# A change to a kernel

A Trainium2 kernel in raw Bass. Each change is traced through the code before it is run; then its result is given, and at the end why.

## The inputs

From the reference program:

~~~python
D_MODEL = 1024
BATCH = 1
SEQ = 512
DEPTH = 2
CTX_LEN = 256
GRID_W = 64
N_EVEN = (DEPTH + 1) // 2
N_ODD = DEPTH // 2
EPS = 1e-6
D_FOURIER = D_MODEL // 2
N_FOURIER_GROUPS = 4
FOURIER_GROUP_DIM = D_FOURIER // N_FOURIER_GROUPS
D_HYENA = D_MODEL // 2
HYENA_EMB_DIM = 33
HYENA_BANDS = (HYENA_EMB_DIM - 1) // 2
HYENA_FILTER_WIDTH = 64
HYENA_TARGET = 1e-2
HYENA_FAST_DECAY_PCT = 0.3
HYENA_SLOW_DECAY_PCT = 1.5
HYENA_MIN_DECAY = math.log(HYENA_TARGET) / HYENA_FAST_DECAY_PCT
HYENA_MAX_DECAY = math.log(HYENA_TARGET) / HYENA_SLOW_DECAY_PCT
MLA_HEADS = 16
Q_LORA_RANK = 256
KV_LORA_RANK = 128
QK_NOPE_DIM = 64
QK_ROPE_DIM = 32
V_HEAD_DIM = 64
QK_HEAD_DIM = QK_NOPE_DIM + QK_ROPE_DIM
ROPE_THETA = 10000.0
Q_BLOCK = 128
D_FF = 2816
N_MEM = 256
DA_HEADS = 4
DA_HEAD_DIM = 64
DA_V_DIM = 2 * DA_HEAD_DIM
DA_WIDTH = DA_HEADS * DA_V_DIM
HG_HEADS = 4
HG_DK = 128
HG_DV = 128
HG_WIDTH = HG_HEADS * HG_DV
HG_CHUNK = 64
HG_MIN_FORGET = 1e-20
MX_HEADS = 4
CONV_W = 3
def setup_inputs(seed=0):
    out = dict(first_inputs(seed))
    for name, value in second_inputs(seed + 1).items():
        if name != "x":
            out[name + "_2"] = value
    return out
def setup_inputs(seed=0):
    import zlib
    import numpy as np
    out = dict(_drawn_inputs(seed))
    spreads = {}
    factors = {'ctx': 3.252,
     'norm1': 7.996,
     'norm2': 33.733,
     'b_mod': 3.244,
     'ffn_conv_b': 64.0,
     'hy_conv_b': 8.0,
     'hy_filt_b1': 8.0,
     'hy_filt_b2': 8.0,
     'hy_filt_b3': 8.0,
     'hy_freq': 8.0,
     'mla_q_a_norm': 63.108,
     'mla_kv_a_norm': 64.0,
     'mla_q_norm': 58.258,
     'mla_k_norm': 64.0,
     'da_lambda_2': 3.129,
     'da_norm_g_2': 33.149,
     'hg_lb_fwd_2': 8.0,
     'hg_lb_bwd_2': 8.0,
     'hg_norm_g_2': 29.293,
     'conv_b_2': 6.651,
     'mem_2': 4.727,
     'w_mem_kv_2': 4.661}
    for name, (base, spread) in spreads.items():
        noise = np.random.default_rng([zlib.crc32(name.encode()), seed]).standard_normal(out[name].shape)
        drawn = base * np.exp(spread * noise) if base else spread * noise
        out[name] = __import__('jax').numpy.asarray(drawn.astype(out[name].dtype))
    for name, factor in factors.items():
        out[name] = (out[name] * factor).astype(out[name].dtype)
    return out
~~~

## The kernel

This version passes the check below. Parts that the changes do not touch are left out, as marked.

~~~python
import math
from contextlib import ExitStack
from functools import partial
import numpy as np
import concourse.bass as bass
from concourse import mybir
ALU = mybir.AluOpType
ACT = mybir.ActivationFunctionType
AX = mybir.AxisListType.X
F32 = mybir.dt.float32
F32R = mybir.dt.float32r
I32 = mybir.dt.int32
U8 = mybir.dt.uint8
D = 1024
S = 512
SC = 256
DFF = 2816
FT = DFF // 128
EPS = 1e-6
# ... lines 20 to 22 left out
SPLITS = 3
SLOT = 1024
NT = 8
ARENA = 27200
PCOLS = {}
# ... lines 28 to 34 left out
    PCOLS[_n] = _at
    _at += _w
NP = _at
ROWS = {"mla_q_norm": 0, "mla_k_norm": 96, "da_norm_g_2": 192, "hg_norm_g_2": 448, "da_lambda_2": 704}
# ... lines 39 to 43 left out
    def up(self, *key):
        self.n += 1
        if key:
            assert Steps.counted or key not in self.value, key
            self.value[key] = self.n
        return self.sem, 1
    def at(self, *key):
        if not Steps.counted:
            return self.sem, self.value.get(key, 0)
        return self.sem, self.value[key]
    def now(self):
        return self.sem, self.n
    def mark(self, *key):
        self.value[key] = self.n
# ... lines 58 to 73 left out
    def take(self, *key):
        b = next(x for x in self.turn if x not in self.kept)
        self.turn.remove(b)
        self.turn.append(b)
        self.former[key], self.holder[b] = self.holder[b], key
        self.place[key] = b
        return b
    def emptied(self, key, steps, *name):
        up = steps.up(*name)
        self.empty[key] = (steps.sem, steps.n)
        return up
    def free(self, *key):
        before = self.former[key]
        if before is None:
            return None, 0
        return self.empty[before] if Steps.counted else (None, 0)
# ... lines 90 to 97 left out
    def wait_ge(self, sem, value):
        if value > self.met.get(id(sem), 0):
            self.met[id(sem)] = value
            self.e.wait_ge(sem, value)
# ... lines 102 to 111 left out
        self.reciprocal, self.memset, self.copy_predicated = e.reciprocal, e.memset, e.copy_predicated
# ... lines 113 to 116 left out
        self.copy, self.activation, self.mul = e.copy, e.activation, e.mul
# ... lines 118 to 128 left out
    def raw(self, src, n, parts=128):
        if self.n == len(self.order):
            self.order.append((src, parts, n))
        self.n += 1
        return self.n - 1
# ... lines 134 to 138 left out
    def next(self):
        self.p += 1
        self.ask(self.p + SPLITS)
        return self.p - 1
    def here(self, name):
        at = self.beside.setdefault(self.n, [])
        if name not in at:
            at.append(name)
    def ap(self, r):
        src, parts, n = self.order[r]
        return self.tile[0:parts, r % SLOTS, 0:n]
    def landed(self, r):
        return self.sems[r % SLOTS], 16 * (r // SLOTS + 1)
    def frees(self, r, steps, *name):
        up = steps.up(*name)
        self.freed[r] = (steps.sem, steps.n)
        return up
# ... lines 156 to 159 left out
        self.key, self.units = key, units
        self.last, self.kt = units[-1][0], units[-1][2]
class Linear:
    def __init__(self, ring, name):
        self.ring, self.name, self.groups = ring, name, []
    def group(self, key, srcs):
        units = []
        for src, n, k0, k1 in srcs:
            units.append((len(self.ring.splits), k0, k1))
            self.ring.splits.append((src, n))
        self.groups.append(Group(key, units))
        return self
    def rows(self, src, n0, n1, kt, per=8, k0=0, kind="n"):
        for n in range(n0, n1):
            self.group((kind, n) if kind != "n" else n,
                       [(src[n][:, (k0 + a) * 128:(k0 + min(a + per, kt)) * 128], (min(a + per, kt) - a) * 128,
                         a, min(a + per, kt)) for a in range(0, kt, per)])
        return self
def last_of(gen):
    for _ in gen:
        pass
def program(nc, dr, out):
    ctx = ExitStack()
    with ctx:
        def sb(name, shape, dt=F32):
            return ctx.enter_context(nc.sbuf_tensor(name, shape, dt))
        def sem(name):
            return ctx.enter_context(nc.semaphore(name))
        X = sb("X", [128, 8, S])
        CX = sb("CX", [128, 8, SC])
        ringt = sb("ring", [128, SLOTS, SLOT])
        pv = sb("pv", [128, NP])
# ... lines 192 to 198 stand in the diff
        masks = sb("masks", [128, 5 * 128], U8)
        T = sb("T", [128, NT, 512])
        WH = sb("WH", [128, SPLITS, SLOT], F32R)
        WL = sb("WL", [128, SPLITS, SLOT], F32R)
# ... lines 203 to 206 left out
        HX = nc.alloc_sbuf_tensor_at("HX", [128, 8, 2, S], F32R, offset=base + 4 * 12288)
        HC = nc.alloc_sbuf_tensor_at("HC", [128, 8, 2, SC], F32R, offset=base + 4 * 20480)
        PS = [ctx.enter_context(nc.psum_tensor(f"ps{i}", [128, 512], F32)) for i in range(8)]
        bank = Banks()
        ring = Ring(ringt, [sem(f"ring{i}_landed") for i in range(SLOTS)])
# ... lines 212 to 215 left out
        split, mod, nm, lin, filt, four = (works[x] for x in ("split", "mod", "norm", "lin", "filt", "four"))
        hy, fw, mla, att, trn, da, mem, hg, st0 = (works[x] for x in ("hyena", "ffn", "mla", "att", "turn", "da", "mem",
                                                                     "hgrn", "start"))
# ... lines 219 to 221 left out
        def ps(*key):
            return PS[bank.place[key]]
        def col(name, i, parts=128):
            return pv[0:parts, PCOLS[name] + i:PCOLS[name] + i + 1]
        def buf(off, *dims):
            n = 1
            for d in dims:
                n *= d
            assert off + n <= ARENA, (off, n)
            a = AR[:, off:off + n]
            if len(dims) == 2:
                a = a.rearrange("p (a b) -> p a b", a=dims[0])
            elif len(dims) == 3:
                a = a.rearrange("p (a b c) -> p a b c", a=dims[0], b=dims[1])
            return a
# ... lines 237 to 240 left out
        halves = (hx, hc)
# ... lines 242 to 244 left out
        def ffn_plan(name, wname, dname, i, nst):
# ... lines 246 to 250 left out
            for p in range(len(sizes)):
# ... lines 252 to 254 left out
                L.rows(down, 0, 8, sizes[p], per=6, k0=L.bounds[p], kind=p)
                L.down_last.append(L.groups[-1].last)
            return L
# ... lines 258 to 264 stand in the diff
        for l_ in range(2):
            t_ = Linear(ring, f"tok{l_}")
# ... lines 267 to 321 left out
        def linear_pe(pe, L, ins, beside=None, groups=None, front=0):
# ... lines 323 to 351 left out
        def token_pe(pe, L, g, ready, beside=None):
            bs = [bank.take(L.name, g.key, t) for t in range(4)]
            for p, k0, k1 in g.units:
                assert ring.next() == p
                pe.wait_ge(*split.g.at("low", p))
                for k in range(k0, k1):
# ... lines 358 to 362 left out
                    for t in range(4):
                        tt = slice(t * 128, t * 128 + 128)
                        if k == 0:
                            pe.wait_ge(*bank.free(L.name, g.key, t))
                        pe.matmul(PS[bs[t]][:, :], xh[:, tt], high, k == 0, False)
                        pe.matmul(PS[bs[t]][:, :], xh[:, tt], low, False, False)
                        m = pe.matmul(PS[bs[t]][:, :], xl[:, tt], high, False, k == 7)
# ... lines 370 to 398 stand in the diff
                yield
# ... lines 400 to 427 stand in the diff
                d = sm[:, 80 + 8 * s:88 + 8 * s]
# ... lines 429 to 449 stand in the diff
                    act.wait_ge(*nm.v.at("first", name, k - 4 if k > 4 else 1))
                act.activation(T[:, 2 + k % 4 if k else r, 0:N], src(k), ACT.Square).then_inc(*nm.a.up("square", name, k))
        def first_sums_v(dve, name, N, r):
            dve.wait_ge(*nm.a.at("square", name, 0))
# ... lines 454 to 463 left out
        def total_pe(pe, name, acc, N, last, done, bname="sum"):
# ... lines 465 to 478 left out
                pool.tensor_copy(T[:, acc, 0:N], src).then_inc(*nm.g.up("add", name, k))
            else:
                pool.wait_ge(*nm.g.at("add", name, k - 1))
                pool.tensor_tensor(T[:, acc, 0:N], T[:, acc, 0:N], src, ALU.add).then_inc(*nm.g.up("add", name, k))
        def root_v(dve, name, N, DD, r, eps):
            dve.wait_ge(*nm.pe.at("total", name))
            dve.tensor_scalar(T[:, r, 0:N], ps("sum", name)[:, 0:N], 1.0 / DD, eps, ALU.mult,
                              ALU.add).then_inc(*bank.emptied(("sum", name), nm.v, "ms", name))
        def root_a(act, name, N, r):
            act.wait_ge(*nm.v.at("ms", name))
            act.activation(T[:, r, 0:N], T[:, r, 0:N], ACT.Sqrt).then_inc(*nm.a.up("root", name))
        def inverse_v(dve, name, N, r):
            dve.wait_ge(*nm.a.at("root", name))
            dve.reciprocal(T[:, r, 0:N], T[:, r, 0:N]).then_inc(*nm.v.up("inverse", name))
# ... lines 493 to 495 left out
        def mod_streams(name, i, part, gains):
            res = []
            for s in range(2):
                res.append(Stream(name + "xc"[s], lambda k, s=s: xs[s][:, k, :], (S, SC)[s],
                                  lambda k, s=s: sm[:, 80 + 8 * s + k:81 + 8 * s + k],
                                  lambda k, s=s: mods[i][:, part * 8 + k, s:s + 1], halves[s], r=s))
            return res
# ... lines 503 to 508 left out
        def parts_v(dve, name, sts, inplace=False):
# ... lines 510 to 534 left out
        def parts_a(act, name, sts, inplace=False):
# ... lines 536 to 550 left out
        def parts_g(pool, name, sts):
            for j, (k, s) in enumerate(part_items(sts)):
                if in_pool(sts, k, s, False):
                    hi, lo = sts[s].parts(k)
                    pool.wait_ge(*nm.a.at("high", name, j))
                    pool.tensor_tensor(lo, part_d(sts, j, k, s, False), hi,
                                       ALU.subtract).then_inc(*nm.g.up("low", name, j))
        def parts_done(name, sts, s, inplace=False):
            return lambda k: [(nm.g if in_pool(sts, k, s, inplace) else nm.v).at("low", name, k * len(sts) + s)]
        def roots_v(dve, sts):
            for q in sts:
# ... lines 562 to 573 stand in the diff
            if n >= 2:
                act.wait_ge(*nm.g.at("add", q.name + "2", n - 2))
            act.activation(T[:, 4 + n % 2, :], X[:, n, :], ACT.Square).then_inc(*nm.a.up("square", q.name, n))
# ... lines 577 to 584 left out
            mean = ps("mean", q.name)[:, :]
# ... lines 586 to 590 left out
            dve.scalar_tensor_tensor(T[:, 0, :], ps("sum", q.name + "2")[:, :], 1.0 / D, T[:, 2, :], ALU.mult,
                                     ALU.subtract).then_inc(*bank.emptied(("sum", q.name + "2"), nm.v))
            dve.wait_ge(*nm.v.now())
            dve.tensor_scalar(T[:, 0, :], T[:, 0, :], 0.0, LN_EPS, ALU.max, ALU.add).then_inc(*nm.v.up("ms", q.name))
# ... lines 595 to 597 left out
            act.mul(T[:, 1, :], ps("mean", q.name)[:, :], 1.0 / D).then_inc(*nm.a.up("mean", q.name))
# ... lines 599 to 971 left out
            eng.tensor_tensor(a, a, b, ALU.add).then_inc(*steps.up("half", i))
# ... lines 973 to 1015 left out
        def idft_a(act, s):
            L = LEN[s][0]
            act.wait_ge(*hy.v.at("rn"))
            for c in range(4):
                act.wait_ge(*hy.pe.at("idft", s, c))
                act.wait_ge(*hy.pe.at("dft", 1 + s, 3, 0))
                act.activation(last_tile(s, c).rearrange("p (t e) -> p e t", e=2),
                               ps("idft", s, c)[:, 0:L].rearrange("p (e t) -> p e t", e=2), ACT.Identity,
                               scale=rn[:, s, c:c + 1]).then_inc(*bank.emptied(("idft", s, c), hy.a, "last", s, c))
        def idft_v(dve, s):
            for c in range(4):
                t = last_tile(s, c)
                dve.wait_ge(*hy.a.at("last", s, c))
                dve.scalar_tensor_tensor(t, fbuf(O_VV, c, s), col("hy_bias", c), t, ALU.mult, ALU.add).then_inc(*hy.v.up())
                dve.wait_ge(*hy.v.now())
                dve.tensor_tensor(fbuf(O_X0, c, s), t, fbuf(O_X0, c, s), ALU.mult).then_inc(*hy.v.up("out", s, c))
        TILES = ((0, 0), (0, 1), (0, 2), (0, 3), (1, 0), (1, 1))
        def mixer_pe(pe, side):
# ... lines 1034 to 1040 stand in the diff
            next(side)
# ... lines 1042 to 1046 left out
            for i in range(3):
# ... lines 1048 to 1051 left out
                dft_pe(pe, i, 1, r)
# ... lines 1053 to 1059 stand in the diff
            for s in range(2):
                for kt in range(0, LEN[s][1], 2):
                    dve.wait_ge(*hy.pe.at("ut", s, kt))
# ... lines 1063 to 1069 stand in the diff
            next(side)
# ... lines 1071 to 1075 left out
            for i in range(3):
                dft_v(dve, i, 0)
                if i < 2:
                    next(side)
# ... lines 1080 to 1088 stand in the diff
            for s in range(2):
                for kt in range(1, LEN[s][1], 2):
# ... lines 1091 to 1097 stand in the diff
            next(side)
# ... lines 1099 to 1108 left out
            high_a(act, 1, range(4))
# ... lines 1110 to 1116 stand in the diff
            for s, kt in TILES:
# ... lines 1118 to 1132 left out
        def out_ready(s):
            return lambda k: [(trn.g if k < 4 else trn.v).at("low", k, s)]
# ... lines 1135 to 1140 stand in the diff
                    high_a(act, s, [k])
# ... lines 1142 to 1150 left out
                    dve.tensor_tensor(lo, y_of(k, s), hi, ALU.subtract).then_inc(*trn.v.up("low", k, s))
# ... lines 1152 to 1158 left out
                    pool.tensor_tensor(lo, y_of(k, s), hi, ALU.subtract).then_inc(*trn.g.up("low", k, s))
# ... lines 1160 to 1277 left out
        aq = buf(0, 2, 512)
        ckv = buf(1024, 768)
        kpe = buf(1792, 6, 32)
        qtok = buf(1984, 4, 384)
        ktok = buf(3520, 6, 384)
# ... lines 1283 to 1285 left out
        KT = [buf(9408, 4, 768), buf(16192, 4, 768)]
        VT = [buf(5824, 6, 256), CX[:, :, :].rearrange("p a b -> p (a b)")[:, 0:1536].rearrange("p (a b) -> p a b", a=6)]
        O1 = buf(20480, 4, 1024)
        Pb = buf(24576, 2, 768)
        scr = buf(26112, 768)
# ... lines 1291 to 1368 stand in the diff
            if extra != 1.0:
                dve.wait_ge(*W.v.now())
                dve.tensor_scalar(stat[:, 0:n], stat[:, 0:n], extra, None, ALU.mult).then_inc(*W.v.up())
            dve.wait_ge(*W.v.now())
            dve.tensor_tensor(x3, x3, stat[:, 0:n].unsqueeze(2).to_broadcast([128, n, w]), ALU.mult).then_inc(*W.v.up())
            dve.wait_ge(*W.v.now())
            dve.tensor_tensor(x3, x3, gain_row.unsqueeze(1).to_broadcast([128, n, w]), ALU.mult).then_inc(
                *W.v.up("normed", *name))
# ... lines 1377 to 1397 left out
        def turns(h):
            return [(qtok, range(4), lambda g: QT[g][0:96, h, :]),
# ... lines 1400 to 1406 stand in the diff
                b = bank.take("q", n, t)
                pe.wait_ge(*bank.free("q", n, t))
# ... lines 1409 to 1446 left out
        def heads_a(act, n):
            for t in range(4):
                act.wait_ge(*mla.pe.at("q", n, t))
                if n:
                    act.wait_ge(*mla.pe.at("turn", n - 1, 3, 2))
                act.copy(qtok[:, t, :], ps("q", n, t)[:, 0:384]).then_inc(*bank.emptied(("q", n, t), mla.a))
            yield
# ... lines 1454 to 1465 stand in the diff
                yield
                yield
                if x in (1, 4):
                    yield
            for h in range(4):
                heads_evict(act, act.copy, mla.a, n, h, 1)
                yield
            mla.a.mark("made", n)
        def heads_v(dve, n):
            yield
            dve.wait_ge(*mla.v.at("kpe"))
            for t in range(6):
                if n:
                    dve.wait_ge(*mla.pe.at("turn", n - 1, 3, 2))
                dve.tensor_copy(ktok[:, t, :].rearrange("p (h c) -> p h c", h=4)[:, :, 64:96],
                                kpe[:, t, :].unsqueeze(1).to_broadcast([128, 4, 32])).then_inc(*mla.v.up())
            yield
            q3 = qtok.rearrange("p t (h c) -> p (t h) c", h=4)
# ... lines 1484 to 1497 stand in the diff
# ... lines 1498 to 1584 left out
        def heads_attention(n):
            g = n % 2
            return Attention(n, lambda i: QT[g][0:96, i // 4, (i % 4) * 128:(i % 4) * 128 + 128],
                             lambda i: [KT[g][0:96, i // 4, 0:512], KT[g][0:96, i // 4, 512:768]],
                             lambda i, j: VT[g][:, j, (i // 4) * 64:(i // 4) * 64 + 64], SCALE,
                             lambda i: O1[:, i % 4, (4 * n + i // 4) * 64:(4 * n + i // 4) * 64 + 64], 64, Pb, PT,
# ... lines 1591 to 1598 stand in the diff
                for t in range(18):
                    for stage in range(3):
# ... lines 1601 to 1610 stand in the diff
                    scores_pe(pe, A, i)
                elif stage == 1:
# ... lines 1613 to 1619 stand in the diff
                    exp_v(dve, A, i)
                elif stage == 1:
# ... lines 1622 to 1635 stand in the diff
                pe.wait_ge(*bank.free("o", k))
                pe.wait_ge(*att.v.at("out", 3, 15))
                for t in range(4):
                    m = pe.transpose(PS[b][:, t * 128:t * 128 + 128], O1[:, t, k * 128:k * 128 + 128], ident[:, :])
# ... lines 1640 to 1645 stand in the diff
                act.copy(hx(k)[0], ps("o", k)[:, :]).then_inc(*trn.a.up("o", k))
# ... lines 1647 to 1872 left out
        def da_norm_v(dve, l):
            lam_init = 0.8 - 0.6 * math.exp(-0.3 * l)
            g0 = ROWS["da_norm_g_2"] + 128 * l
# ... lines 1876 to 1882 stand in the diff
                head_norm_a(act, da, ("d", l, h), 4, sm[:, 176:180])
# ... lines 1884 to 1889 left out
        rst = buf(26624, 512)
# ... lines 1891 to 2139 left out
        def recurrence(equal, level, far, out, finish):
# ... lines 2141 to 2154 left out
            for e in ends:
                last_of(e)
        def finish_v(dve, l, h):
# ... lines 2158 to 2164 stand in the diff
        def finish_a(act, l, h):
# ... lines 2166 to 2217 left out
        def tensor(pe):
# ... lines 2219 to 2227 left out
            last_of(side)
# ... lines 2229 to 2240 stand in the diff
            mla_out_pe(pe)
            sts = mod_streams("n3", 1, 3, "norm2")[0:1]
# ... lines 2243 to 2245 left out
            for l in range(2):
                ready = parts_done(ins_of[l].name, [ins_of[l]], 0, True)
# ... lines 2248 to 2260 left out
                ln_pe(pe, ln_2[l], lin.v.at("res", L_ffb[l].name, L_ffb[l].groups[-1].key, 0))
# ... lines 2262 to 2268 stand in the diff
            sts = mod_streams("n0", 0, 0, "norm1")
# ... lines 2270 to 2273 left out
            scales_v(dve, 0, "norm1", 1)
            parts_v(dve, "n0", sts)
# ... lines 2276 to 2294 stand in the diff
                tok_v(dve, l)
# ... lines 2296 to 2312 left out
        def scalar(act):
# ... lines 2314 to 2330 left out
            last_of(side)
            parts_a(act, "n0", sts)
# ... lines 2333 to 2348 stand in the diff
# ... lines 2349 to 2394 left out
        def sync(sp):
# ... lines 2396 to 2400 left out
            for r in range(len(ring.order) + 1):
                for name in ring.beside.get(r, ()):
                    if name == "inputs":
                        sp.dma_start(rows[:, :], dr["rows"]).then_inc(*lds["rows"])
                        sp.dma_start(sm[:, 64:68].bitcast(I32), dr["pos"]).then_inc(*lds["pos"])
                        sp.dma_start(sm[:, 68:76], dr["invf2"]).then_inc(*lds["invf"])
# ... lines 2407 to 2413 stand in the diff
                        sp.dma_start(CX[:, :, :], dr["memT"]).then_inc(*lds["mem0"])
                    else:
                        sp.wait_ge(*hg.pe.at("out", 0, 3))
                        sp.wait_ge(*hg.v.at("mix", 0, 3))
                        sp.dma_start(CX[:, :, :], dr["memT"]).then_inc(*lds["mem1"])
                if r < len(ring.order):
                    src, parts, n = ring.order[r]
# ... lines 2421 to 2470 left out
        tt = pos / np.float32(L - 1)
# ... lines 2472 to 2514 left out
        K, N = w.shape[-2:]
# ... lines 2516 to 2519 left out
        K, N = w.shape[-2:]
# ... lines 2521 to 2532 left out
    arr["rows"] = _np.tile(_np.concatenate([a[n].reshape(-1) for n in ROWS])[None, :], (128, 1))
# ... lines 2534 to 2551 left out
    arr["mla_w_a"] = tiled(a["mla_w_in"][0][:, :384])
    arr["mla_w_kpe"] = tiled(a["mla_w_in"][0][:, 384:416], 32)[0]
# ... lines 2554 to 2566 left out
    arrays, dr = {}, {}
# ... lines 2568 to 2570 left out
        dr[name] = nc.dram_tensor(f"in_{name}", v.shape, _mybir.dt.from_np(v.dtype), kind="ExternalInput").ap()
# ... lines 2572 to 2576 left out
~~~

## The check

Each version is built for the chip and then run in the instruction-level simulator with its race detector on. The run must end, and the outputs must be finite and agree with the reference within bounds. A version can fail by a data race, a semaphore race, a deadlock, NaN or inf, wrong values, a read of memory that it has not written, or a refusal by the build. The simulator fills memory that was never written with NaN and refuses most reads of bytes that still belong to an earlier tile.

## Change 1, to the kernel above

~~~diff
--- before.py
+++ after.py
@@ -192,7 +192,7 @@
         rows = sb("rows", [128, NROW])
         mods = [sb("mod0", [128, 48, 2]), sb("mod1", [128, 48, 2])]
         cs = sb("cs", [128, 8, 32])
-        pick = sb("pick", [128, 2])
+        pick = sb("pick", [128, 32])
         sm = sb("sm", [128, 256])
         ident = sb("ident", [128, 128])
         ones = sb("ones", [128, 128])
@@ -258,7 +258,7 @@
         L_in = Linear(ring, "fh_in").rows(dr["fh_w_in"], 0, 16, 8)
         L_out = Linear(ring, "fh_out").rows(dr["fh_w_out"], 0, 8, 8)
         L_ffn0 = ffn_plan("ffn0", "ffn_w_up", "ffn_w_down", 0, 2)
-        L_a = Linear(ring, "mla_a").rows(dr["mla_w_a"], 0, 3, 8).group("kpe", [(dr["mla_w_kpe"], 256, 0, 8)])
+        L_a = Linear(ring, "mla_a").rows(dr["mla_w_a"], 0, 3, 8)
         L_o = Linear(ring, "mla_o").rows(dr["mla_w_o"], 0, 8, 8)
         L_ffn1 = ffn_plan("ffn1", "ffn_w_up", "ffn_w_down", 1, 1)
         L_tok, L_mq, L_hg, L_hv, L_mix, L_ffb = [], [], [], [], [], []
@@ -370,29 +370,50 @@
                 m.then_inc(*split.pe.up("used", p))
                 if beside is not None:
                     next(beside, None)
+        PLACE = {c: i for i, c in enumerate((*range(0, 10), 12, 13, 14, 15, 10, 11, *range(16, 24)))}
+        def row_of(c):
+            return T[:, 6 + PLACE[c] % 2, :]
+        def rows_pe(pe, c):
+            b = bank.take("mod", c)
+            pe.wait_ge(*bank.free("mod", c))
+            for q in range(4):
+                r = ring.raw(dr["w_mod"][c // 12][c % 12][q], 1024)
+                pe.wait_ge(*ring.landed(r))
+                for j in range(2):
+                    k = 2 * q + j
+                    o = PS[b][32 * (k % 4):32 * (k % 4) + 32, :]
+                    m = pe.matmul(o, cs[:, k, :], ring.ap(r)[:, j * 512:j * 512 + 512], k < 4, k >= 4)
+                m.then_inc(*ring.frees(r, mod.pe, "row", c, q))
+        def turned_pe(pe, c, b, at):
+            pe.wait_ge(*mod.a.at("row", c))
+            for j in range(4):
+                o = PS[b][:, at + 2 * j:at + 2 * j + 2]
+                m = pe.matmul(o, row_of(c)[:, j * 128:j * 128 + 128], pick[:, 0:2], True, True)
+            m.then_inc(*mod.pe.up("turned", c))
+        def row_a(act, c):
+            act.wait_ge(*mod.pe.at("row", c, 3))
+            i = PLACE[c]
+            if i >= 2:
+                act.wait_ge(*mod.pe.at("turned", next(x for x in PLACE if PLACE[x] == i - 2)))
+            act.copy(row_of(c), ps("mod", c)[:, :]).then_inc(*bank.emptied(("mod", c), mod.a, "row", c))
+        def added_v(dve, key, c, n):
+            i, f = c // 12, c % 12
+            at = PCOLS["b_mod"] + 48 * i + 4 * f
+            dve.wait_ge(*mod.pe.at("turned", c + n - 1))
+            dve.tensor_tensor(mods[i][:, 4 * f:4 * f + 4 * n, :],
+                              ps(*key)[:, 0:8 * n].rearrange("p (a b) -> p a b", b=2),
+                              pv[:, at:at + 4 * n].unsqueeze(2).to_broadcast([128, 4 * n, 2]),
+                              ALU.add).then_inc(*bank.emptied(key, mod.v, "added", c))
         def adaln_pe(pe, chunks):
             def turned(c):
-                pe.wait_ge(*mod.a.at("row", c))
                 b = bank.take("mod_t", c)
                 pe.wait_ge(*bank.free("mod_t", c))
-                for j in range(4):
-                    m = pe.matmul(PS[b][:, 2 * j:2 * j + 2], T[:, 6 + c % 2, j * 128:j * 128 + 128], pick[:, :], True,
-                                  True)
-                m.then_inc(*mod.pe.up("turned", c))
+                turned_pe(pe, c, b, 0)
             before = None
             pe.wait_ge(*mod.a.at("cond"))
             pe.wait_ge(*mod.v.at("pick"))
             for c in chunks:
-                b = bank.take("mod", c)
-                pe.wait_ge(*bank.free("mod", c))
-                for q in range(4):
-                    r = ring.raw(dr["w_mod"][c // 12][c % 12][q], 1024)
-                    pe.wait_ge(*ring.landed(r))
-                    for j in range(2):
-                        k = 2 * q + j
-                        o = PS[b][32 * (k % 4):32 * (k % 4) + 32, :]
-                        m = pe.matmul(o, cs[:, k, :], ring.ap(r)[:, j * 512:j * 512 + 512], k < 4, k >= 4)
-                    m.then_inc(*ring.frees(r, mod.pe, "row", c, q))
+                rows_pe(pe, c)
                 if before is not None:
                     turned(before)
                 before = c
@@ -400,28 +421,31 @@
             turned(before)
         def adaln_a(act, chunks):
             for c in chunks:
-                act.wait_ge(*mod.pe.at("row", c, 3))
-                if c >= 2:
-                    act.wait_ge(*mod.pe.at("turned", c - 2))
-                act.copy(T[:, 6 + c % 2, :], ps("mod", c)[:, :]).then_inc(
-                    *bank.emptied(("mod", c), mod.a, "row", c))
+                row_a(act, c)
                 yield
         def adaln_v(dve, chunks):
-            def added(c):
-                i, f = c // 12, c % 12
-                at = PCOLS["b_mod"] + 48 * i + 4 * f
-                dve.wait_ge(*mod.pe.at("turned", c))
-                dve.tensor_tensor(mods[i][:, 4 * f:4 * f + 4, :],
-                                  ps("mod_t", c)[:, 0:8].rearrange("p (a b) -> p a b", a=4),
-                                  pv[:, at:at + 4].unsqueeze(2).to_broadcast([128, 4, 2]),
-                                  ALU.add).then_inc(*bank.emptied(("mod_t", c), mod.v, "added", c))
             before = None
             for c in chunks:
                 if before is not None:
-                    added(before)
+                    added_v(dve, ("mod_t", before), before, 1)
                 before = c
                 yield
-            added(before)
+            added_v(dve, ("mod_t", before), before, 1)
+        def some_pe(pe, c0, n):
+            b = bank.take("mod_n", c0)
+            pe.wait_ge(*bank.free("mod_n", c0))
+            for c in range(c0, c0 + n):
+                rows_pe(pe, c)
+                if c > c0:
+                    turned_pe(pe, c - 1, b, 8 * (c - 1 - c0))
+            turned_pe(pe, c, b, 8 * (c - c0))
+        def some_a(act, c0, n, waits=()):
+            for done in waits:
+                act.wait_ge(*done)
+            for c in range(c0, c0 + n):
+                row_a(act, c)
+        def some_v(dve, c0, n):
+            added_v(dve, ("mod_n", c0), c0, n)
         def scales_v(dve, i, name, part):
             dve.wait_ge(*mod.v.now())
             for s in range(2):
@@ -429,21 +453,6 @@
                 dve.scalar_tensor_tensor(d, mods[i][:, part * 8:part * 8 + 8, s], 1.0,
                                          pv[:, PCOLS[name] + 8 * i:PCOLS[name] + 8 * i + 8],
                                          ALU.add, ALU.mult).then_inc(*nm.v.up())
-        def squares_a(act, name, src, N, KT, waits=()):
-            for k in range(KT):
-                for done in waits:
-                    act.wait_ge(*done)
-                if k >= 4:
-                    act.wait_ge(*nm.pe.at("sum", name, k - 4))
-                act.activation(T[:, 2 + k % 4, 0:N], src(k), ACT.Square).then_inc(*nm.a.up("square", name, k))
-        def squares_pe(pe, name, N, KT):
-            b = bank.take("sum", name)
-            pe.wait_ge(*bank.free("sum", name))
-            for k in range(KT):
-                pe.wait_ge(*nm.a.at("square", name, k))
-                pe.matmul(PS[b][:, 0:N], ones[:, :], T[:, 2 + k % 4, 0:N], k == 0,
-                          k == KT - 1).then_inc(*nm.pe.up("sum", name, k))
-            nm.pe.mark("total", name)
         def first_sums_a(act, name, src, N, r):
             for k in range(8):
                 if k >= 4:
@@ -562,12 +571,14 @@
                 root_v(dve, q.name, q.N, D, q.r, EPS)
             for q in sts:
                 inverse_v(dve, q.name, q.N, q.r)
-        def norm_v(dve, name, sts):
+        def norm_v(dve, name, sts, c0, n):
             roots_v(dve, sts)
             parts_v(dve, name, sts)
-        def norm_a(act, name, sts):
+            some_v(dve, c0, n)
+        def norm_a(act, name, sts, c0, n):
             for q in sts:
                 root_a(act, q.name, q.N, q.r)
+            some_a(act, c0, n, [nm.pe.at("total", q.name) for q in sts])
             parts_a(act, name, sts)
         def ln_sums_a(act, q, n, done):
             act.wait_ge(*done)
@@ -1034,7 +1045,6 @@
             for s in range(2):
                 turn_u_pe(pe, s)
             next(side)
-            next(side)
             tb = tables_pe(pe)
             for s, kt in TILES:
                 tile_pe(pe, tb, s, kt)
@@ -1053,7 +1063,6 @@
                 next(side)
             idft_pe(pe, 0)
             next(side)
-            next(side, None)
             idft_pe(pe, 1)
             last_of(side)
         def mixer_v(dve, side):
@@ -1063,7 +1072,6 @@
                     dve.tensor_copy(ut[s][:, kt, :], ps("ut", s, kt)[:, :]).then_inc(
                         *bank.emptied(("ut", s, kt), hy.v, "ut", s, kt))
                 hy.v.mark("ut", s)
-            next(side)
             next(side)
             for s, kt in TILES:
                 tile_v(dve, s, kt)
@@ -1080,9 +1088,8 @@
                 dft_v(dve, i, 1)
                 product_v(dve, i)
                 next(side)
+            idft_v(dve, 0)
             next(side)
-            idft_v(dve, 0)
-            next(side, None)
             idft_v(dve, 1)
             last_of(side)
         def mixer_a(act, side):
@@ -1091,7 +1098,6 @@
                     act.wait_ge(*hy.pe.at("ut", s, kt))
                     act.copy(ut[s][:, kt, :], ps("ut", s, kt)[:, :]).then_inc(*bank.emptied(("ut", s, kt), hy.a))
                 hy.a.mark("ut", s)
-            next(side)
             next(side)
             for s, kt in TILES:
                 tile_a(act, s, kt)
@@ -1110,7 +1116,6 @@
             idft_a(act, 0)
             next(side)
             high_a(act, 0, range(4))
-            next(side, None)
             idft_a(act, 1)
             last_of(side)
         def mixer_g(pool):
@@ -1135,6 +1140,7 @@
         def out_pe(pe):
             linear_pe(pe, L_out, lambda g: [(halves[s], (S, SC)[s], out_ready(s)) for s in range(2)], front=2)
             totals_pe(pe, ["n1x", "n1c"])
+            some_pe(pe, 10, 2)
         def out_a(act):
             for k in range(4, 8):
                 for s in range(2):
@@ -1291,78 +1297,87 @@
         st = sm[:, 224:256]
         st2 = sm[:, 160:184]
         SCALE = 96 ** -0.5
-        SMALL = (("qa", 2, 512, 256, 0), ("kv", 1, 512, 128, 1), ("kvc", 1, 256, 128, 0))
-        def small_src(name):
-            if name == "qa":
-                return lambda k: aq[:, k, :]
-            return lambda k: ckv[:, 0:512] if name == "kv" else ckv[:, 512:768]
+        sq, KP = buf(7360, 4, 512), buf(9408, 768)
+        epsq, rkv = sm[:, 200:204], sm[:, 204:210]
         def low_rank_pe(pe):
             sts = mod_streams("n2", 1, 0, "norm1")
             def ready(s):
                 return parts_done("n2", sts, s)
-            linear_pe(pe, L_a, lambda g: [(halves[s], (S, SC)[s], ready(s)) for s in range(1 + (g.key == 2))],
-                      groups=L_a.groups[0:3], front=2)
-            g = L_a.groups[3]
-            p = ring.next()
-            pe.wait_ge(*split.g.at("low", p))
-            b = bank.take("kpe")
-            pe.wait_ge(*bank.free("kpe"))
+            linear_pe(pe, L_a, lambda g: [(halves[s], (S, SC)[s], ready(s)) for s in range(1 + (g.key == 2))], front=2)
+            r = ring.raw(dr["mla_w_kpe"], 256)
+            pe.wait_ge(*ring.landed(r))
+            bs = [bank.take("kpe", i) for i in range(2)]
+            for i, (N, parts) in enumerate(((S, buf(12288, 8, 2, 512)), (SC, buf(20480, 8, 2, 256)))):
+                pe.wait_ge(*bank.free("kpe", i))
+                for half in range(2):
+                    for x in range(2):
+                        for j in range(4):
+                            k = 4 * half + j
+                            m = pe.matmul(PS[bs[i]][32 * j:32 * j + 32, 0:N], ring.ap(r)[:, k * 32:k * 32 + 32], parts[:, k, x, :],
+                                          half == 0 and x == 0, half == 1 and x == 1)
+            m.then_inc(*ring.frees(r, mla.pe, "kpe rows"))
+            b = bank.take("stat")
+            pe.wait_ge(*bank.free("stat"))
+            pe.wait_ge(*mla.a.at("low"))
+            for t in range(4):
+                for k in range(2):
+                    pe.matmul(PS[b][:, t:t + 1], sq[:, k, t * 128:t * 128 + 128], ones[:, 0:1], k == 0, k == 1)
             for t in range(6):
-                for k in range(8):
-                    src = (HX, HC)[t // 4]
-                    tt = slice((t % 4) * 128, (t % 4) * 128 + 128)
-                    c = slice(k * 32, k * 32 + 32)
-                    o = PS[b][:, t * 32:t * 32 + 32]
-                    pe.matmul(o, src[:, k, 0, tt], WH[:, p % SPLITS, c], k == 0, False)
-                    pe.matmul(o, src[:, k, 0, tt], WL[:, p % SPLITS, c], False, False)
-                    m = pe.matmul(o, src[:, k, 1, tt], WH[:, p % SPLITS, c], False, k == 7)
-            m.then_inc(*split.pe.up("used", p))
-            for name, KT_, N, DD, r in SMALL:
-                squares_pe(pe, name, N, KT_)
+                m = pe.matmul(PS[b][:, 4 + t:5 + t], sq[:, 2 + t // 4, t % 4 * 128:t % 4 * 128 + 128], ones[:, 0:1], True, True)
+            m.then_inc(*mla.pe.up("stat"))
+            b = bank.take("kpe_t")
+            pe.wait_ge(*bank.free("kpe_t"))
+            pe.wait_ge(*mla.a.at("kpe"))
+            for t in range(6):
+                m = pe.matmul(PS[b][:, t * 32:t * 32 + 32], KP[:, t * 128:t * 128 + 128], pick[:, :], True, True)
+            m.then_inc(*mla.pe.up("kpe"))
         def low_rank_a(act):
             for g in L_a.groups:
                 cast_to(act, g.last + 2)
-                if g.key == "kpe":
-                    continue
                 act.wait_ge(*split.pe.at("used", g.last))
+                gain = col("mla_q_a_norm", g.key) if g.key < 2 else col("mla_kv_a_norm", 0)
                 for s in range(1 + (g.key == 2)):
+                    N = (S, SC)[s]
+                    o = ps(L_a.name, g.key, s)[:, 0:N]
                     dst = aq[:, g.key, :] if g.key < 2 else ckv[:, 0:512] if s == 0 else ckv[:, 512:768]
-                    act.copy(dst, ps(L_a.name, g.key, s)[:, 0:(S, SC)[s]]).then_inc(
-                        *bank.emptied((L_a.name, g.key, s), mla.a))
+                    act.activation(sq[:, g.key + s, 0:N], o, ACT.Square).then_inc(*mla.a.up())
+                    act.activation(dst, o, ACT.Identity, scale=gain).then_inc(*bank.emptied((L_a.name, g.key, s), mla.a))
+                mla.a.mark("low")
+            act.wait_ge(*mla.pe.at("kpe rows"))
+            for i, N in enumerate((S, SC)):
+                act.copy(KP[:, i * S:i * S + N], ps("kpe", i)[:, 0:N]).then_inc(*bank.emptied(("kpe", i), mla.a))
+            mla.a.mark("kpe")
             cast_to(act, g.last + 3)
-            act.wait_ge(*mla.a.now())
-            before = ()
-            for name, KT_, N, DD, r in SMALL:
-                squares_a(act, name, small_src(name), N, KT_, before)
-                before = [nm.pe.at("sum", name, KT_ - 1)]
-            for name, KT_, N, DD, r in SMALL:
-                root_a(act, name, N, r)
+            act.wait_ge(*mla.v.at("mean kv"))
+            act.activation(rkv, rkv, ACT.Sqrt).then_inc(*mla.a.up("root kv"))
         def low_rank_v(dve):
-            dve.wait_ge(*split.pe.at("used", L_a.groups[3].last))
-            dve.tensor_copy(kpe, ps("kpe")[:, 0:192].rearrange("p (a b) -> p a b", a=6)).then_inc(
-                *bank.emptied(("kpe",), mla.v, "kpe"))
-            for name, KT_, N, DD, r in SMALL:
-                src = small_src(name)
-                root_v(dve, name, N, DD, r, EPS)
-                inverse_v(dve, name, N, r)
-                dve.wait_ge(*nm.v.now())
-                for k in range(KT_):
-                    gain = col("mla_q_a_norm", k) if name == "qa" else col("mla_kv_a_norm", 0)
-                    dve.scalar_tensor_tensor(src(k), src(k), gain, T[:, r, 0:N], ALU.mult, ALU.mult).then_inc(*nm.v.up())
-            nm.v.mark("small")
+            dve.wait_ge(*mla.pe.at("stat"))
+            dve.tensor_scalar(rkv, ps("stat")[:, 4:10], 1.0 / 128, EPS, ALU.mult, ALU.add).then_inc(*mla.v.up("mean kv"))
+            dve.tensor_scalar(epsq, ps("stat")[:, 0:4], EPS / 256, EPS * EPS, ALU.mult, ALU.add).then_inc(
+                *bank.emptied(("stat",), mla.v))
+            dve.wait_ge(*mla.pe.at("kpe"))
+            dve.tensor_copy(kpe, ps("kpe_t")[:, 0:192].rearrange("p (a b) -> p a b", a=6)).then_inc(
+                *bank.emptied(("kpe_t",), mla.v, "kpe"))
+            dve.wait_ge(*mla.a.at("root kv"))
+            dve.reciprocal(rkv, rkv).then_inc(*mla.v.up("small"))
         def low_rank_g(pool):
             for g in L_a.groups:
                 rest_to(pool, g.last + 2)
             rest_to(pool, g.last + 3)
-        def head_norm_v(dve, W, name, x3, n, w, gain_row, scratch, stat, eps, extra=1.0):
+        def head_norm_v(dve, W, name, x3, n, w, gain_row, scratch, stat, extra=1.0, eps_of=None):
             s3 = scratch[:, 0:n * w].rearrange("p (a b) -> p a b", a=n)
             dve.wait_ge(*W.v.now())
             dve.tensor_tensor(s3, x3, x3, ALU.mult).then_inc(*W.v.up())
             dve.wait_ge(*W.v.now())
             dve.tensor_reduce(stat[:, 0:n], s3, AX, ALU.add).then_inc(*W.v.up())
             dve.wait_ge(*W.v.now())
-            dve.tensor_scalar(stat[:, 0:n], stat[:, 0:n], 1.0 / w, eps, ALU.mult, ALU.add).then_inc(
-                *W.v.up("ms", *name))
+            if eps_of is None:
+                dve.tensor_scalar(stat[:, 0:n], stat[:, 0:n], 1.0 / w, EPS, ALU.mult, ALU.add).then_inc(
+                    *W.v.up("ms", *name))
+            else:
+                by_tile = stat[:, 0:n].rearrange("p (t h) -> p t h", h=4)
+                dve.scalar_tensor_tensor(by_tile, by_tile, 1.0 / w, eps_of, ALU.mult, ALU.add).then_inc(
+                    *W.v.up("ms", *name))
             yield
             dve.wait_ge(*W.a.at("root", *name))
             dve.reciprocal(stat[:, 0:n], stat[:, 0:n]).then_inc(*W.v.up())
@@ -1400,7 +1415,7 @@
                     (ktok, range(4), lambda g: KT[g][0:96, h, 0:512]),
                     (ktok, range(4, 6), lambda g: KT[g][0:96, h, 512:768])]
         def heads_pe(pe, n):
-            pe.wait_ge(*nm.v.at("small"))
+            pe.wait_ge(*mla.a.at("low"))
             r = ring.raw(dr["mla_w_uq"][n], 768)
             pe.wait_ge(*ring.landed(r))
             for t in range(4):
@@ -1454,12 +1469,13 @@
             for t in range(6):
                 act.wait_ge(*mla.pe.at("kv", n, t))
                 kv = ps("kv", n, t)[:, :].rearrange("p (h c) -> p h c", h=4)
-                act.copy(ktok[:, t, :].rearrange("p (h c) -> p h c", h=4)[:, :, 0:64], kv[:, :, 0:64]).then_inc(
-                    *mla.a.up())
+                act.wait_ge(*mla.v.at("small"))
+                act.activation(ktok[:, t, :].rearrange("p (h c) -> p h c", h=4)[:, :, 0:64], kv[:, :, 0:64], ACT.Identity,
+                               scale=rkv[:, t:t + 1]).then_inc(*mla.a.up())
                 if n >= 2:
                     act.wait_ge(*att.pe.at("values", n - 2, 15))
-                act.copy(VT[n % 2][:, t, :].rearrange("p (h c) -> p h c", h=4), kv[:, :, 64:128]).then_inc(
-                    *bank.emptied(("kv", n, t), mla.a, "kv", n, t))
+                act.activation(VT[n % 2][:, t, :].rearrange("p (h c) -> p h c", h=4), kv[:, :, 64:128], ACT.Identity,
+                               scale=rkv[:, t:t + 1]).then_inc(*bank.emptied(("kv", n, t), mla.a, "kv", n, t))
             yield
             for x in range(5):
                 head_norm_a(act, mla, (n, x), 8, st2)
@@ -1484,14 +1500,14 @@
             k3 = ktok.rearrange("p t (h c) -> p (t h) c", h=4)
             dve.wait_ge(*mla.a.at("kv", n, 5))
             for j in range(2):
-                yield from head_norm_v(dve, mla, (n, j), q3[:, 8 * j:8 * j + 8, :], 8, 96, rows[:, 0:96], scr, st2, EPS)
+                yield from head_norm_v(dve, mla, (n, j), q3[:, 8 * j:8 * j + 8, :], 8, 96, rows[:, 0:96], scr, st2,
+                                       eps_of=epsq[:, 2 * j:2 * j + 2].unsqueeze(2).to_broadcast([128, 2, 4]))
                 yield
             dve.wait_ge(*lds["rope"])
             rope_v(dve, qtok.rearrange("p t (h c) -> p t h c", h=4))
             yield
             for j in range(3):
-                yield from head_norm_v(dve, mla, (n, 2 + j), k3[:, 8 * j:8 * j + 8, :], 8, 96, rows[:, 96:192], scr, st2,
-                                       EPS)
+                yield from head_norm_v(dve, mla, (n, 2 + j), k3[:, 8 * j:8 * j + 8, :], 8, 96, rows[:, 96:192], scr, st2)
                 yield
             rope_v(dve, ktok[:, 0:4, :].rearrange("p t (h c) -> p t h c", h=4))
             mla.v.mark("heads", n)
@@ -1591,8 +1607,9 @@
                              [mla.v.at("made", n), mla.a.at("made", n)])
         def latent(run, heads, last_mod):
             for x, _ in enumerate(heads(0)):
-                if x % 4 == 2:
+                if x % 3 == 2:
                     next(last_mod, None)
+            last_of(last_mod)
             for n in range(4):
                 beside = heads(n + 1) if n < 3 else iter(())
                 A = heads_attention(n)
@@ -1601,10 +1618,7 @@
                         if 0 <= t - stage < 16:
                             run(stage, A, t - stage)
                     next(beside, None)
-                    if t % 4 == 2:
-                        next(last_mod, None)
                 last_of(beside)
-            last_of(last_mod)
         def latent_pe(pe):
             def run(stage, A, i):
                 if stage == 0:
@@ -1613,7 +1627,7 @@
                     turn_pe(pe, A, i)
                 else:
                     values_pe(pe, A, i)
-            latent(run, lambda n: heads_pe(pe, n), adaln_pe(pe, range(16, 24)))
+            latent(run, lambda n: heads_pe(pe, n), adaln_pe(pe, range(18, 22)))
         def latent_v(dve):
             def run(stage, A, i):
                 if stage == 0:
@@ -1622,14 +1636,14 @@
                     turn_v(dve, A, i)
                 else:
                     values_v(dve, A, i)
-            latent(run, lambda n: heads_v(dve, n), adaln_v(dve, range(16, 24)))
+            latent(run, lambda n: heads_v(dve, n), adaln_v(dve, range(18, 22)))
         def latent_a(act):
             def run(stage, A, i):
                 if stage == 0:
                     exp_a(act, A, i)
                 elif stage == 1:
                     turn_a(act, A, i)
-            latent(run, lambda n: heads_a(act, n), adaln_a(act, range(16, 24)))
+            latent(run, lambda n: heads_a(act, n), adaln_a(act, range(18, 22)))
         def mla_out_pe(pe):
             for k in range(8):
                 b = bank.take("o", k)
@@ -1640,6 +1654,7 @@
                 m.then_inc(*trn.pe.up("o", k))
             linear_pe(pe, L_o, lambda g: [(hx, S, lambda k: [trn.v.at("o", k)])])
             totals_pe(pe, ["n3x"])
+            some_pe(pe, 22, 2)
         def mla_out_a(act):
             for k in range(8):
                 act.wait_ge(*trn.pe.at("o", k))
@@ -1876,7 +1891,7 @@
             dve.wait_ge(*da.a.at("out", l, 15))
             for h in range(4):
                 yield from head_norm_v(dve, da, ("d", l, h), MIXD[:, :, h * 128:h * 128 + 128], 4, 128,
-                                       rows[:, g0:g0 + 128], buf(6144, 512), sm[:, 176:180], EPS, extra=1.0 - lam_init)
+                                       rows[:, g0:g0 + 128], buf(6144, 512), sm[:, 176:180], extra=1.0 - lam_init)
                 yield
         def da_norm_a(act, l):
             for h in range(4):
@@ -2158,7 +2173,7 @@
             g0 = ROWS["hg_norm_g_2"] + 128 * l
             x3 = MIXH[:, :, h * 128:h * 128 + 128]
             dve.wait_ge(*hg.a.at("out", l, h))
-            yield from head_norm_v(dve, hg, ("h", l, h), x3, 4, 128, rows[:, g0:g0 + 128], rst, sm[:, 176:180], EPS)
+            yield from head_norm_v(dve, hg, ("h", l, h), x3, 4, 128, rows[:, g0:g0 + 128], rst, sm[:, 176:180])
             yield
             dve.wait_ge(*hg.v.now())
             dve.tensor_tensor(x3, x3, gt[:, :, h * 128:h * 128 + 128], ALU.mult).then_inc(*hg.v.up("mix", l, h))
@@ -2229,12 +2244,13 @@
             ring.ask(SPLITS)
             ring.here("inputs")
             in_pe(pe, filter_pe(pe))
-            side = adaln_pe(pe, range(4, 16))
+            side = adaln_pe(pe, (*range(4, 10), *range(12, 16)))
             mixer_pe(pe, side)
             out_pe(pe)
             sts = mod_streams("n1", 0, 3, "norm2")
             ffn_pe(pe, L_ffn0, lambda s: parts_done("n1", sts, s))
             totals_pe(pe, ["n2x", "n2c"])
+            some_pe(pe, 16, 2)
             low_rank_pe(pe)
             ring.here("rope")
             latent_pe(pe)
@@ -2262,7 +2278,7 @@
         def vector(dve):
             dve.wait_ge(*lds["pv"])
             dve.wait_ge(*lds["ident"])
-            dve.tensor_reduce(pick[:, :], ident[:, :].rearrange("p (g s) -> p s g", g=4)[:, 0:2, :], AX,
+            dve.tensor_reduce(pick[:, :], ident[:, :].rearrange("p (g s) -> p s g", g=4), AX,
                               ALU.add).then_inc(*mod.v.up("pick"))
             dve.wait_ge(*lds["masks"])
             dve.tensor_copy(masks[:, :], buf(20480, 640).bitcast(I32)).then_inc(*st0.v.up("masks"))
@@ -2276,19 +2292,19 @@
             in_v(dve, filter_v(dve))
             lin.v.mark("in end")
             dve.wait_ge(*filt.a.at("sine", "sin"))
-            side = adaln_v(dve, range(4, 16))
+            side = adaln_v(dve, (*range(4, 10), *range(12, 16)))
             mixer_v(dve, side)
             out_v(dve)
             scales_v(dve, 0, "norm2", 4)
-            norm_v(dve, "n1", mod_streams("n1", 0, 3, "norm2"))
+            norm_v(dve, "n1", mod_streams("n1", 0, 3, "norm2"), 10, 2)
             ffn1_v(dve, L_ffn0)
             scales_v(dve, 1, "norm1", 1)
-            norm_v(dve, "n2", mod_streams("n2", 1, 0, "norm1"))
+            norm_v(dve, "n2", mod_streams("n2", 1, 0, "norm1"), 16, 2)
             low_rank_v(dve)
             latent_v(dve)
             mla_out_v(dve)
             scales_v(dve, 1, "norm2", 4)
-            norm_v(dve, "n3", mod_streams("n3", 1, 3, "norm2")[0:1])
+            norm_v(dve, "n3", mod_streams("n3", 1, 3, "norm2")[0:1], 22, 2)
             ffn1_v(dve, L_ffn1)
             ln_v(dve, ln_in)
             for l in range(2):
@@ -2333,16 +2349,16 @@
             cast_to(act, SPLITS - 1)
             in_a(act, filter_a(act))
             lin.a.mark("in end")
-            side = adaln_a(act, range(4, 16))
+            side = adaln_a(act, (*range(4, 10), *range(12, 16)))
             mixer_a(act, side)
             out_a(act)
-            norm_a(act, "n1", mod_streams("n1", 0, 3, "norm2"))
+            norm_a(act, "n1", mod_streams("n1", 0, 3, "norm2"), 10, 2)
             ffn1_a(act, L_ffn0, ["n2x", "n2c"])
-            norm_a(act, "n2", mod_streams("n2", 1, 0, "norm1"))
+            norm_a(act, "n2", mod_streams("n2", 1, 0, "norm1"), 16, 2)
             low_rank_a(act)
             latent_a(act)
             mla_out_a(act)
-            norm_a(act, "n3", mod_streams("n3", 1, 3, "norm2")[0:1])
+            norm_a(act, "n3", mod_streams("n3", 1, 3, "norm2")[0:1], 22, 2)
             last_ffn_a(act, L_ffn1, ln_in, lambda j, n: col("ffn_conv_w", 66 + 22 * j + n),
                        lambda n: col("ffn_conv_b", 22 + n), False)
             ln_a(act, ln_in)
@@ -2407,7 +2423,7 @@
                         sp.dma_start(zin[0:33, :], dr["zT"]).then_inc(*lds["z"])
                         sp.dma_start(wf[0:64, :], dr["filt_w"]).then_inc(*lds["fw"])
                     elif name == "rope":
-                        sp.wait_ge(*nm.v.at("small"))
+                        sp.wait_ge(*mla.v.at("small"))
                         sp.dma_start(tabs, dr["rope1f"].rearrange("p (a b) -> p a b", a=4)).then_inc(*lds["rope"])
                     elif name == "mem0":
                         sp.wait_ge(*lin.v.at("res", "ffn1", (1, 7), 0))
~~~

### Trace

1. The hunks in order.
 - `pick` goes from `[128, 2]` to `[128, 32]`.
 - `L_a` loses its kpe group.
 - adaLN is split into `rows_pe`, `turned_pe`, `row_a` and `added_v`. `PLACE` picks T slot 6 or 7. New `some_pe/a/v` use banks `mod_n` and `mod`.
 - `squares_*` are deleted. `norm_v` and `norm_a` carry a chunk pair.
 - The mixer loses two `next(side)` per engine.
 - `out_pe`, `mla_out_pe` and `tensor` gain `some_pe` for 10-11, 22-23 and 16-17.
 - The low-rank part is rewritten: `sq`, `KP`, `epsq`, `rkv`, and banks kpe 0/1, stat and kpe_t.
 - `head_norm_v` gains `eps_of`. The heads scale K and V by `rkv`.
 - `latent` runs chunks 18-21 before attention.
 - `pick` is reduced over all 32 columns. The rope DMA waits on `mla.v` "small".

2. `pick`: `ident` viewed as `p s g` and reduced over g gives `pick[p,s] = 1` where p mod 32 = s, for s in 0..31. All 32 columns are written before `mod.v.up("pick")`. `pick[:, 0:2]` equals the old tensor. Growth is 120 bytes per partition.

3. `PLACE`: 0..9 keep their places, 12..15 take 10..13, 10 and 11 take 14 and 15, and 16..23 keep theirs. Parity never changes. For c=12, i=10, ACT waits for turned 8. For c=10, i=14, it waits for turned 14. For c=16 it waits for turned 10+(14-14)=10. Each awaited turn has been issued earlier on PE, so each slot of T is read before it is overwritten.

4. Are the chunks ready when used? Chunk f fills columns 4f..4f+3, so part q needs f = 2q and 2q+1. n1 uses parts 3 and 4 of layer 0, chunks 6-9, made in the mixer. n2 uses parts 0 and 1 of layer 1, chunks 12-15, also in the mixer. Part 2 (16, 17) is added at the end of `norm_v("n2")`, part 5 of layer 0 (10, 11) before `ffn1_v`, parts 3 and 4 (18-21) in `latent`, and 22, 23 before the last FFN. `scales_v` waits on `mod.v.now()`. Vector reads follow in program order with earlier semaphore waits available; the gate readers themselves are left out.

5. Mixer counts: the generator now gives 10 yields where it gave 12. On each of PE, DVE and ACT one plain `next` and one defaulted `next` go. Visible Vector calls drop from 9+x to 7+x, where x stands for calls in unprinted lines. Plain calls before were 8+x ≤ 12, so x ≤ 4. If x were 4 the new 11 plain calls would exhaust 10 yields. The unprinted lines settle x; x=3 makes both totals exact (12 and 10). Nothing printed shows a mismatch.

6. `some_pe(pe, 10, 2)`: it takes `mod_n`, then `mod` 10 and `mod` 11. Turned 10 goes to columns 0..7 and turned 11 to 8..15, each a closed start-and-stop matmul. A later `first_mm` clears bits, not data, as the Trainium skill's PSUM page says, so columns 0..7 survive. `added_v` waits for turned(11) and reads 16 columns as 8 by 2. This matches `4 * n` = 8.

7. Does `row_a` overwrite a norm accumulator in T 6 or 7? `some_a` first waits for `nm.pe.at("total", ...)` of every stream, so PE has read the accumulators. Whether `parts_v` uses T 6 or 7 as scratch meanwhile is in left-out lines. That stays unproved.

8. Can the pair deadlock? ACT runs roots, then `some_a`, then `parts_a`. DVE needs roots (already issued), then waits in `parts_v` for ACT. PE waits for ring slots, for banks emptied earlier and for ACT's `mod.a.at("row", c)`, and `some_v` comes after turned. Eight raw loads enter the ring behind the already-ordered split `last+3`. With few slots, one raw load may need that split cast first. `low_rank_a` has `cast_to(act, g.last + 3)` after its loop for such a case; the ends of `out_a`, `ffn1_a` and of the `mla_out` linear are left out. This is the main unseen risk.

9. Low-rank ring order: three splits of L_a, the third `next` ordering split last+3, then the kpe raw. ACT has cast to last+2 in its loop before it waits for "kpe rows". PE's kpe matmuls need the raw, HX/HC and their banks emptied, so ACT's later `cast_to(last + 3)` does not block them. It needs used(last), already issued.

10. kpe matmuls: weights `[:, k*32:k*32+32]`, output partitions 32j..32j+31, k = 4·half + j. Order is (half, x, j), with `first_mm` only at half 0, x 0. Would j=1's start clear j=0's bits? The clearing is per bank and quadrant by the PSUM page, so the four groups are independent. `buf(12288,8,2,512)` ends at 20480 and `buf(20480,8,2,256)` at 24576, exactly HX and HC. Weights and parts are both fp32. High plus low over two halves gives all eight k. `ready(s)` for both streams was waited on in groups 0-2.

11. KP holds four partial sums; the matmul with `pick` adds the quadrants and turns tokens onto partitions, six blocks of 32 columns = 192. `mla.a.at("kpe")` covers both copies, and DVE waits for `mla.pe.at("kpe")`.

12. Statistic: `sq` slots 0, 1 (q), 2 (kv x), 3 (kv ctx). For t=5, `2 + 5//4` = 3 with columns 128..255, inside the written 256. `mark("low")` ends after group 2. Each column's group closes before the next starts, so shared-bank bits do no harm. `emptied(("stat",))` is on the second, later DVE reader.

13. Arithmetic: without the q scale r, the head norm needs eps/r² = EPS·(sum/256 + EPS), which is `EPS/256` times the sum plus `EPS*EPS`. Rows 8j..8j+7 of `q3` are tiles 2j, 2j+1 by four heads, matching `epsq[:, 2*j:2*j+2]` broadcast to `[128, 2, 4]`. K nope and V get `rkv` per token tile; kpe stays unscaled. The gains go in through the ACT scale, while squares are taken from the ungained PSUM.

14. Memory: `sq` 7360..9408 and KP 9408..10176 avoid VT[0] (5824..7360) and HX at 12288. KT[0] overlays KP only after PE has read it for kpe, since its turns come later on PE. ACT's first write there follows `split.pe.at("used", g.last)`, behind PE's FFN reads. `sm` 200..210 avoids the printed uses 64-76, 80-96, 160-184 and 224-256.

15. Handshake: PE stat → DVE "mean kv" → ACT root → DVE reciprocal "small" → ACT heads. ACT copies KP before waiting for "mean kv", and PE needs only "low" and "kpe". No cycle. The rope DMA waits for "small", behind every PE read of HX and HC.

16. Banks: sum x, sum c, mod_n, mod 16, mod 17, three of L_a, then the ninth take reuses sum x if no bank is kept. kpe 1 then waits for `some_v(16)`, which needs turned 17, issued earlier. It closes.

17. `latent`: four yields are driven at x = 2, 5, 8, 11 alike on the three engines, then `last_of` closes. Attention no longer carries chunks, and 22-23 come later.

18. Weighing: every printed wait, shape and formula closes. The riskiest new access is the PE read of HX/HC as fp32 for kpe, closed by `ready(s)` in the L_a groups. What remains is ring casting before the new raws and T scratch in the parts, both unprinted. The forecast is a pass, with a deadlock the next likeliest.

Verdict before the run: it passes the check (chance of passing: 69 in 100).

### Result

The version read memory that it had not written, or went out of bounds.

~~~text
RuntimeError: Attempt to read data for sbuf tensor AR_49 (id: 23) accessed memory that's potentially conflicting with
  - HX_51 (line 207, 
~~~

## Trying a fix

The message says that a read through `AR_49` touched bytes that conflict with `HX_51`, whose own location is given as line 207; the text is cut after that. `HX` is a separate tensor laid over the arena at element 12288, and `HC` one at 20480. The parts of "n2" go into `HX` and `HC`, and the old kpe matmuls read them by those names. The change sets the fault off with `enumerate(((S, buf(12288, 8, 2, 512)), (SC, buf(20480, 8, 2, 256))))`: the addresses match, but `buf` slices `AR`, which no longer owns those bytes. No wait can change the owner. The repair must read through the owning tensors and keep fp32 operands beside the fp32 ring weights. `.bitcast(F32)` on `HX` and `HC` supplies both; the `HC` half has the same slip.

~~~diff
--- before.py
+++ after.py
@@ -1308,5 +1308,5 @@
             pe.wait_ge(*ring.landed(r))
             bs = [bank.take("kpe", i) for i in range(2)]
-            for i, (N, parts) in enumerate(((S, buf(12288, 8, 2, 512)), (SC, buf(20480, 8, 2, 256)))):
+            for i, (N, parts) in enumerate(((S, HX), (SC, HC))):
                 pe.wait_ge(*bank.free("kpe", i))
                 for half in range(2):
@@ -1314,5 +1314,5 @@
                         for j in range(4):
                             k = 4 * half + j
-                            m = pe.matmul(PS[bs[i]][32 * j:32 * j + 32, 0:N], ring.ap(r)[:, k * 32:k * 32 + 32], parts[:, k, x, :],
+                            m = pe.matmul(PS[bs[i]][32 * j:32 * j + 32, 0:N], ring.ap(r)[:, k * 32:k * 32 + 32], parts[:, k, x, :].bitcast(F32),
                                           half == 0 and x == 0, half == 1 and x == 1)
             m.then_inc(*ring.frees(r, mla.pe, "kpe rows"))
~~~

Both streams are now read through the tensors that hold the parts, with the same bytes, shapes and waits, so the ownership conflict goes. No space, semaphore or bank count changes. The new risk is the bitcast of an F32R slice, though the kernel already bitcasts slices to I32. Faults behind the stop may still show: the statistics, the scaled heads, the shared chunk bank for 22 and 23, and the ring before it. Their printed waits and formulas close, so a pass is likelier. Chance of passing: 73 in 100.

The patched version passed the check.

The run confirms that the parts of both streams may be read for kpe through `HX` and `HC` with the bitcast; the patched version was not run on a chip. That the n2 parts are written through these names rests partly on left-out lines, the definitions of `hx` and `hc`. The patch only quiets the check: PE reads the same bytes as fp32, with no added wait. It gives up no overlap and no part of the change.

## Why change 1 failed

The deciding rule is the stated check, which refuses a read of bytes that still belong to an earlier tile; the message shows that it goes by tensor, not by address alone. Before the change the kpe loop took `src = (HX, HC)[t // 4]`, so it read by the owning names.

The `ready(s)` waits in the L_a groups already order PE after the writers, so by the code only the checker objects. The failing form on a chip: not run.

The trace in hindsight. Step 10 went wrong. It observed that the two `buf` views end at 20480 and 24576, "exactly HX and HC", and took equal addresses as proof of a sound read. It never asked under which name the bytes had been written. The printed `alloc_sbuf_tensor_at` lines, the `AR` slice in `buf`, and the check's sentence on bytes that belong to an earlier tile point to the conflict before any run.

Step 18 named this very access as the riskiest and closed it with `ready(s)`, which proves order but not ownership.

Step 16 miscounts. L_a takes four banks, since group 2 has two streams, so its last take is the ninth. kpe 0 is the tenth and kpe 1 the eleventh. If no bank is kept, kpe 1 still follows mod_n, so its conclusion stands. Step 8's ring concern was not shown as a fault; the patched version keeps those lines and passes.

Step 5 also miscounts. The visible Vector calls in the old mixer are nine plain ones and one defaulted, 10+x in all, and eight plain ones, 8+x, remain after the change. Both totals are exact (12 and 10) at x = 2, not 3, and x = 3 would already give 11 plain calls for 10 yields. The patched version keeps these lines, so the mixer is not the fault.

Step 17 is off at its end. The printed `heads_a` yields 18 times, so on ACT the calls go on at x = 14 and 17; the one at x = 14 already runs the four-chunk generator to its end, and `last_of` finds nothing left. This does no harm, because these calls have a default.

To carry over. When a change reads a region through a raw view of the arena in place of the tensor placed over it, check which name last wrote those bytes, not only that addresses and waits agree; a type change belongs in a bitcast of the owning tensor.
